# A change to a kernel

A Trainium2 kernel in raw Bass. Each change is traced through the code before it is run; then its result is given, and at the end why.

## The inputs

From the reference program:

~~~python
D_MODEL = 2048
BATCH = 1
SEQ = 512
DEPTH = 1
S5_WIDTH = D_MODEL // 4
S5_GROUP = 16
S5_GROUPS = S5_WIDTH // S5_GROUP
S5_STATE = 64
S5_DT_MIN = 1e-3
S5_DT_MAX = 1e-1
POOL_WIDTH = D_MODEL // 4
POOL_WINDOWS = (2, 4, 8, 16)
POOL_NGROUPS = len(POOL_WINDOWS)
POOL_GROUP = POOL_WIDTH // POOL_NGROUPS
GLA_HEADS = 4
GLA_V_WIDTH = D_MODEL // 2
GLA_K_WIDTH = GLA_V_WIDTH // 2
GLA_DK = GLA_K_WIDTH // GLA_HEADS
GLA_DV = GLA_V_WIDTH // GLA_HEADS
GLA_GATE_RANK = 16
GLA_TAU = 16.0
GLA_CHUNK = 64
MIX_WIDTH = S5_WIDTH + POOL_WIDTH + GLA_V_WIDTH
IN_SPLITS = (S5_WIDTH, POOL_WIDTH, GLA_K_WIDTH, GLA_K_WIDTH, GLA_V_WIDTH, GLA_GATE_RANK, GLA_V_WIDTH)
IN_WIDTH = sum(IN_SPLITS)
D_FF = 5632
CONV_WIDTH = 3
PLE_DIM = 256
EPS = 1e-6
kernel_name = "hymba_s5_pool_gla_hybrid"
~~~

The reference program's inputs, by name, type and shape:

~~~text
x: float32 [1, 512, 2048]
p: float32 [1, 1, 512, 256]
norm_mix_w: float32 [1, 2048]
w_in: float32 [1, 2048, 4112]
s5_a_re: float32 [1, 32, 64]
s5_a_im: float32 [1, 32, 64]
s5_log_dt: float32 [1, 32]
s5_b_re: float32 [1, 32, 64, 16]
s5_b_im: float32 [1, 32, 64, 16]
s5_c_re: float32 [1, 32, 16, 64]
s5_c_im: float32 [1, 32, 16, 64]
s5_d: float32 [1, 512]
s5_w_glu: float32 [1, 512, 512]
s5_b_glu: float32 [1, 512]
pool_w: float32 [1, 4, 128, 128]
pool_scale: float32 [1, 512]
gla_w_a2: float32 [1, 16, 512]
gla_b_a: float32 [1, 512]
gla_norm_w: float32 [1, 256]
w_out: float32 [1, 2048, 2048]
norm_ffn_w: float32 [1, 2048]
w_up: float32 [1, 2048, 11264]
conv_w: float32 [1, 3, 5632]
conv_b: float32 [1, 5632]
w_down: float32 [1, 5632, 2048]
norm_ple_w: float32 [1, 2048]
w_ple: float32 [1, 256, 2048]
w_pg: float32 [1, 2048, 2048]
final_norm_w: float32 [2048]
~~~

## The kernel

This version passes the check below. Parts that the changes do not touch are left out, as marked.

~~~python
from contextlib import ExitStack, contextmanager
import math
import concourse.bass as bass
from concourse import mybir
P = 128
SEQ = 512
D = 2048
KT = D // P
D_FF = 5632
FT = D_FF // P
QUARTERS = 4
QT = FT // QUARTERS
PLE_KT = 2
# ... lines 14 to 17 left out
PAIRS = 16
STATES = 64
POOL_TILES = 4
HEADS = 4
CHUNK = 64
CHUNKS = SEQ // CHUNK
DV = 256
RANK = 16
N_U, N_Q, N_K, N_G, N_V, N_POOL, N_R = 0, 4, 8, 12, 13, 21, 25
IN_TILES = 33
OUT0 = IN_TILES
FFN0 = OUT0 + KT
UP = 2 * QT
PER_QUARTER = UP + KT
PLE0 = FFN0 + QUARTERS * PER_QUARTER
# ... lines 33 to 45 left out
TWO_PI = 2.0 * math.pi
INV_2PI = 1.0 / TWO_PI
PI2_A = 6.28125
PI2_B = round((TWO_PI - PI2_A) * 2 ** 20) / 2 ** 20
PI2_C = TWO_PI - PI2_A - PI2_B
TO_INT = 1.5 * 2.0 ** 23
TO_2_16 = 1.5 * 2.0 ** 7
SIN_SCALE = 6.283185
# ... lines 54 to 60 left out
        self.sem, self.at, self.n = sem, 0, 0
# ... lines 62 to 67 left out
def repeat(eng, times, **per):
    start = {k: c.at for k, (c, _) in per.items()}
    seen = {k: c.n for k, (c, _) in per.items()}
    with eng.Fori(0, times) as i:
        for k, (c, m) in per.items():
            c.at = start[k] + i * m
        yield i
    for k, (c, m) in per.items():
        assert c.n - seen[k] == m, (k, c.n - seen[k], m)
        c.at, c.n = start[k] + times * m, seen[k] + times * m
def build(nc, A):
    with ExitStack() as ctx:
        def sb(name, shape, dt=F32, where=ctx):
            return where.enter_context(nc.sbuf_tensor(name, shape, dt))
        def sem(name):
            return ctx.enter_context(nc.semaphore(name))
        xs_hi = sb("xs_hi", [P, KT, SEQ], F32R)
        xs_lo = sb("xs_lo", [P, KT, SEQ], F32R)
# ... lines 86 to 88 left out
        Y = sb("Y", [P, KT, SEQ])
# ... lines 90 to 94 left out
        def par(name, i=0, n=1):
            if isinstance(i, int):
                return params[:, PC[name] + i:PC[name] + i + n]
            return params[:, bass.ds(i + PC[name], n)]
        mix = ExitStack()
        QKV = sb("QKV", [P, KT, SEQ], where=mix)
# ... lines 101 to 107 left out
        CM = sb("CM", [P, 2, PAIRS, 32], where=s5)
        s5s = sb("s5s", [P, 17, PAIRS], where=s5)
# ... lines 110 to 125 left out
        mix.close()
        outp = ExitStack()
# ... lines 128 to 136 stand in the diff
        conv_in = sb("conv_in", [P, SEQ + 2])
        conv_acc = sb("conv_acc", [P, SEQ])
        silu_g = sb("silu_g", [P, SEQ])
        val = sb("val", [P, SEQ])
        sq = sb("sq", [P, SEQ])
        ss = sb("ss", [P, SEQ])
        cos_t = [Y[:, 8 + b, :] for b in range(2)]
        sin_t = [Y[:, 10 + b, :] for b in range(2)]
        v_re = [Y[:, 12 + b, :] for b in range(2)]
        v_im = [Y[:, 14 + b, :] for b in range(2)]
        B_in = [QKV[:, 8 + c, :] for c in range(2)]
        B_bar = [QKV[:, 10 + c, :] for c in range(2)]
        B_prod = QKV[:, 12, :]
# ... lines 150 to 152 left out
        glu_gate = [Y[:, 9, :], Y[:, 10, :], Y[:, 11, :], Y[:, 15, :]]
        window = [Y[:, 12, :], Y[:, 13, :]]
# ... lines 155 to 161 stand in the diff
        sq_used = sem("sq_used")
        s5_in = sem("s5_in")
# ... lines 164 to 167 left out
        p_in = sem("p_in")
        w_in = [sem(f"w_landed{s}") for s in range(2)]
        hi_made = sem("hi_made")
        lo_made = sem("lo_made")
        tile_done = sem("tile_done")
        evacuated = sem("evacuated")
        xs_hi_made = sem("xs_hi_made")
        xs_lo_made = sem("xs_lo_made")
        ones_set = sem("ones_set")
        squared = sem("squared")
        sum_spread = sem("sum_spread")
        var_made = sem("var_made")
        root_made = sem("root_made")
# ... lines 181 to 187 stand in the diff
        cm_made = sem("cm_made")
        trig_made = sem("trig_made")
# ... lines 190 to 236 left out
        mid_lo_made = sem("mid_lo_made")
        p_hi_made = sem("p_hi_made")
        p_lo_made = sem("p_lo_made")
# ... lines 240 to 247 left out
        h_made = sem("h_made")
        step_turns = sem("step_turns")
        turns_made = sem("turns_made")
        diag_made = sem("diag_made")
# ... lines 252 to 254 left out
        lo_begun = sem("lo_begun")
        scaled = sem("scaled")
# ... lines 257 to 262 stand in the diff
        def landed(eng, c, e=0):
            eng.wait_ge(w_in[c % 2], (e + c // 2 + 1) * 16)
        def in_width(n):
            return W_G if n == N_G else W_FULL
        def in_bank(n):
            return n if n < 4 else n % 2
# ... lines 269 to 272 left out
        def _(sp):
# ... lines 274 to 277 left out
            for n in range(IN_TILES):
                src = A["w_in_g"] if n == N_G else A["w_in"][n - (n > N_G)]
# ... lines 280 to 297 left out
                if n == HEAD_SLOT + 2:
                    sp.wait_ge(states_made, PAIRS)
                    sp.dma_start(Y[:, 12:16, :], A["w_glu"]).then_inc(glu_in, 16)
                if n == HEAD_SLOT + 5:
                    sp.wait_ge(glu_done, 4)
                    sp.dma_start(w_pool, A["w_pool"]).then_inc(wpool_in, 16)
            for s in range(2):
                weights(OUT0 + s, 0, A["w_out"][s], W_FULL)
# ... lines 306 to 311 stand in the diff
            with sp.Fori(0, QUARTERS) as q:
                with sp.Fori(0, QT) as i:
                    for s in range(2):
                        weights(FFN0 + s, q * HALF_Q + i, A["w_up"][q * UP + 2 * i + s], W_FULL)
# ... lines 316 to 324 stand in the diff
                for s in range(2):
                    weights(PG0 + s, i, A["w_pg"][2 * i + s], W_FULL)
            for t in range(KT):
                from_pool = t % 3 == 2 and t // 3 < POOL_OUT
                j = t // 3 if from_pool else POOL_OUT + t - min((t + 1) // 3, POOL_OUT)
                sp.wait_ge(*((out_pool_made, j + 1) if from_pool else (out_made, j + 1 - POOL_OUT)))
                sp.dma_start(A["out"][:, j, :], Y[:, j, :]).then_inc(written, 16)
            sp.wait_ge(written, 16 * KT)
        @block.tensor
        def _(pe):
            def product(out, w_h, w_l, x_h, x_l, first, last):
# ... lines 336 to 348 stand in the diff
                nc.tensor.matmul(out[:], ones[:], src, start=True, stop=True).then_inc(sum_spread, 1)
            def sum_tokens(n_squares, parts, out, done):
                if n_squares:
                    pe.wait_ge(sq_used, n_squares)
                for j in range(4):
                    for e, src in enumerate(parts):
                        m = nc.tensor.matmul(out[:, j:j + 1], src[:, j * P:(j + 1) * P], ones[:, 0:1],
                                             start=e == 0, stop=e == len(parts) - 1)
                m.then_inc(done, 1)
# ... lines 358 to 389 left out
            def glu(j):
                if j == 0:
                    pe.wait_ge(gelu_made, S5_TILES)
                    pe.wait_ge(glu_in, 16)
                if j == 1:
                    pe.wait_ge(logits_out, 1)
                if j == 2:
                    pe.wait_ge(sc_masked, 1)
                if j == 3:
                    pe.wait_ge(glu_sig, 3)
                for k in range(S5_TILES):
                    m = nc.tensor.matmul(bank[(6, 7, 5, 5)[j]][:], Y[:, 12 + k, j * P:(j + 1) * P], Y[:, k, :],
                                         start=k == 0, stop=k == S5_TILES - 1)
                m.then_inc(glu_done, 1)
# ... lines 404 to 460 left out
            def head_o(h):
# ... lines 462 to 464 left out
                for e in range(2):
                    es = slice(e * P, (e + 1) * P)
                    for j in range(4):
                        nc.tensor.matmul(bank[6 + e][:, j * P:(j + 1) * P], v_tok[:, j, es], sc[:, j, :],
                                         start=True, stop=False, skip_group_check=True)
                        for c in (2 * j, 2 * j + 1):
                            if c >= 1:
                                ts = slice(c * CHUNK, (c + 1) * CHUNK)
# ... lines 473 to 482 left out
            for n in range(IN_TILES):
                pe.wait_ge(*((lo_begun, 1) if n == 0 else (lo_made, n + 1)))
                if n >= 4:
                    pe.wait_ge(evacuated, n - 1)
                def before(k, n=n):
                    if n == 0:
# ... lines 489 to 498 stand in the diff
                            glu(3)
                        if n in (HEAD_SLOT + 5, HEAD_SLOT + 7):
                            mix_pool(n - HEAD_SLOT - 4)
                        if n in norm_slot:
                            head_norm(norm_slot.index(n))
                    if k == KT - 4 and n in norm_slot:
# ... lines 505 to 511 stand in the diff
                    read_states(n - READ_SLOT)
                if BU_SLOT <= n < BU_SLOT + PAIRS:
                    bu(n - BU_SLOT)
                s = n - HEAD_SLOT
                if s >= 3 and s % 2 == 1:
# ... lines 517 to 529 stand in the diff
                    mix_pool(s - 4)
            for n in (OUT0, OUT0 + 1):
                pe.wait_ge(lo_made, n + 1)
                pe.wait_ge(evacuated, n - 1)
                def before(k, n=n):
                    if n == OUT0:
                        pe.wait_ge(xs_lo_made, KT + k + 1)
                tile(n % 2, bank[n % 2][:], xs_hi, xs_lo, KT, before)
            with pe.Fori(1, KT // 2) as i:
# ... lines 539 to 563 stand in the diff
                slot = (PLE0 + s) % 2
# ... lines 565 to 574 left out
            with pe.Fori(0, KT // 2) as i:
                for s in range(2):
                    pe.wait_ge(lo_made, 2 * i + (PG0 + s + 1))
# ... lines 578 to 584 stand in the diff
            link_count = Count(a_link)
            def link(ins):
                act.wait_ge(a_link, link_count.inc(ins))
            def w_half(c, e=0, width=W_FULL, used=0):
                landed(act, c, e)
                act.wait_ge(tile_done, 2 * e + (c - 1 - used))
# ... lines 591 to 594 left out
            def x_half(k, gain=None):
                scale = 1.0 if gain is None else par(gain, k)
                nc.scalar.activation(xs_hi[:, k, :], Y[:, k, :], ACT.Identity, scale=scale).then_inc(xs_hi_made, 1)
            def square(src, used, made):
                act.wait_ge(evacuated, made)
                act.wait_ge(sq_used, used)
                nc.scalar.activation(sq[:], src, ACT.Square).then_inc(squared, 1)
# ... lines 602 to 650 left out
            def gate_glu(j):
                act.wait_ge(glu_done, j + 1)
                nc.scalar.activation(glu_gate[j], bank[(6, 7, 5, 5)[j]][:], ACT.Sigmoid,
                                     bias=par("b_glu", j)).then_inc(glu_sig, 1)
            def silu_r(k):
# ... lines 656 to 661 stand in the diff
                    x_half(k, "mix")
                if g == 0:
                    landed(act, 0)
                    for half in range(2):
                        hs = slice(half * D // 2, (half + 1) * D // 2)
# ... lines 667 to 684 stand in the diff
            nc.scalar.activation(rstd[:], bank[7][:], ACT.Copy).then_inc(rstd_made, 1)
            for n in range(2, IN_TILES):
# ... lines 687 to 715 left out
                if s in (5, 7, 9):
# ... lines 717 to 727 stand in the diff
                elif k < 8:
# ... lines 729 to 732 left out
            with act.Fori(0, KT // 2 - 1) as i:
# ... lines 734 to 745 stand in the diff
                e = q * HALF_Q + i
                f = q * QT + i
                w_half(FFN0 + 2, e, width)
                act.wait_ge(conv_made, f + 1)
                nc.scalar.activation(silu_g[:], conv_acc[:], ACT.Silu).then_inc(silu_made, 1)
                act.wait_ge(mid_made, f + 1)
                dst = mid_hi[:, i, :] if isinstance(i, int) else mid_hi[:, bass.ds(i, 1), :]
                nc.scalar.activation(dst, val[:], ACT.Copy).then_inc(mid_hi_made, 1)
                w_half(FFN0 + 3, e, width)
            with act.Fori(0, QUARTERS) as q:
                with act.Fori(0, QT - 1) as i:
                    up_pair(q, i, W_FULL)
                up_pair(q, QT - 1, W_DOWN)
                with act.Fori(0, KT // 2 - 1) as i:
                    for s in range(2):
                        w_half(FFN0 + UP + 2 + s, q * HALF_Q + i, W_DOWN)
                        square(Y[:, bass.ds(2 * i + s, 1), :], KT * q + 2 * i + (2 * KT + s),
                               PER_QUARTER * q + 2 * i + (FFN0 + UP + s + 1))
# ... lines 764 to 773 stand in the diff
                    landed(act, PG0)
                    act.wait_ge(ple_done, PLE_PER)
                    nc.scalar.activation(w_hi[PG0 % 2][:], w_raw[PG0 % 2][:], ACT.Copy).then_inc(hi_made, 1)
                act.wait_ge(ple_done, k + 1)
                nc.scalar.activation(ple[:, k, :], bank[3 + k % 4][:], ACT.Copy).then_inc(ple_out, 1)
            w_first(PG0 + 1)
            root(2, rstd[:], val[:])
            def gate(i, s, last):
# ... lines 782 to 788 left out
                src = Y[:, j, :] if isinstance(i, int) else Y[:, bass.ds(j, 1), :]
# ... lines 790 to 801 left out
        def _(dve):
            tt, ts, stt = nc.vector.tensor_tensor, nc.vector.tensor_scalar, nc.vector.scalar_tensor_tensor
            links = Count(v_link)
            def link(ins):
                dve.wait_ge(v_link, links.inc(ins))
            def w_rest(c, e=0, width=W_FULL):
                dve.wait_ge(hi_made, 2 * e + (c + 1))
                tt(w_lo[c % 2][:, 0:width], w_raw[c % 2][:, 0:width], w_hi[c % 2][:, 0:width].bitcast(F32),
                   ALU.subtract).then_inc(lo_made, 1)
            def x_rest(k, stage, gain=None):
                dve.wait_ge(xs_hi_made, stage * KT + k + 1)
                hi = xs_hi[:, k, :].bitcast(F32)
                if gain is None:
                    ins = tt(xs_lo[:, k, :], Y[:, k, :], hi, ALU.subtract)
                else:
                    ins = stt(xs_lo[:, k, :], Y[:, k, :], par(gain, k), hi, ALU.mult, ALU.subtract)
                ins.then_inc(xs_lo_made, 1)
            def add_square(n):
                dve.wait_ge(squared, n + 1)
                tt(ss[:], ss[:], sq[:], ALU.add).then_inc(sq_used, 1)
                dve.wait_ge(sq_used, n + 1)
# ... lines 823 to 828 left out
            def rms(n, spread, v):
                dve.wait_ge(sum_spread, n + 1)
                ts(v, spread[:], 1.0 / D, EPS, ALU.mult, ALU.add).then_inc(var_made, 1)
# ... lines 832 to 840 stand in the diff
                   y.unsqueeze(2).to_broadcast([P, 4, P]), ALU.mult).then_inc(diag, 1)
            def evacuate(n):
                dve.wait_ge(tile_done, n + 1)
                m = RANK if n == N_G else P
                if n < N_Q:
                    dst = Y[:, n, :]
                elif n < N_G:
                    dst = QKV[:, n - N_Q, :]
                elif n == N_G:
                    dst = g_lr[:]
                elif n < N_POOL:
                    dst = QKV[:, 8 + n - N_V, :]
                elif n < N_R:
                    dst = Y[:, 4 + n - N_POOL, :]
                else:
                    if n == N_R + 4:
                        dve.wait_ge(pooled, POOL_TILES)
                    if n == N_R + 6:
# ... lines 859 to 913 stand in the diff
                link(stt(turns[:], iota_t[:], col[1], turns[:], ALU.mult, ALU.subtract))
                link(stt(turns[:], iota_t[:], col[2], turns[:], ALU.mult, ALU.add))
                ts(turns[:], turns[:], 0.5, -0.5, ALU.min, ALU.max).then_inc(turns_made, 1)
            def rotate_scan(i):
# ... lines 918 to 923 stand in the diff
                tt(re, b_re, cos, ALU.mult)
# ... lines 925 to 973 left out
                ins.then_inc(S_made, 1)
# ... lines 975 to 980 stand in the diff
                    m = stt(o, o, par("gla_w", e), bank[2][:], ALU.mult, ALU.mult)
# ... lines 982 to 986 left out
            def scale_pool(g):
                dve.wait_ge(pool_mixed, g + 1)
# ... lines 989 to 994 stand in the diff
                if g == 0:
                    for half in range(2):
                        dve.wait_ge((hi_begun, hi_made)[half], 1)
                        hs = slice(half * D // 2, (half + 1) * D // 2)
                        tt(w_lo[0][:, hs], w_raw[0][:, hs], w_hi[0][:, hs].bitcast(F32),
                           ALU.subtract).then_inc((lo_begun, lo_made)[half], 1)
            w_rest(1)
            for k in range(KT):
                dve.wait_ge(squared, k + 1)
                tt(x_ss, x_ss, x_sq[k % 2], ALU.add).then_inc(sq_used, 1)
# ... lines 1005 to 1015 stand in the diff
            for n in range(2, IN_TILES):
# ... lines 1017 to 1022 left out
                if s in (5, 7):
# ... lines 1024 to 1032 stand in the diff
                    dve.wait_ge(sc_zeroed, 1)
                if s in (0, 2, 4, 6):
# ... lines 1035 to 1042 left out
                    add_skip((n - READ_SLOT) // 4)
                if s in (0, 2, 4, 6):
# ... lines 1045 to 1064 stand in the diff
                out = bank[(OUT0 + s) % 2][:] if isinstance(i, int) else bank[(OUT0 + s) % 2][:].unsqueeze(1)
# ... lines 1066 to 1083 stand in the diff
                e, f = q * HALF_Q + i, q * QT + i
                n = PER_QUARTER * q + 2 * i
                dve.wait_ge(tile_done, n + (FFN0 + 1))
                tt(conv_in[:, 2:], bank[FFN0 % 2][:], rstd[:], ALU.mult).then_inc(evacuated, 1)
                dve.wait_ge(evacuated, n + (FFN0 + 1))
# ... lines 1089 to 1108 left out
            def add_down(q, i, s, follow, width):
# ... lines 1110 to 1115 left out
                else:
                    y, out = Y[:, bass.ds(j, 1), :], out.unsqueeze(1)
                tt(y, y, out, ALU.add).then_inc(evacuated, 1)
                w_rest(follow, q * HALF_Q + (i if width == W_DOWN else 0), width)
                add_square(KT * q + j + 2 * KT)
            with repeat(dve, QUARTERS, links=(links, 2 * QT + 1)) as q:
                with repeat(dve, QT - 1, links=(links, 2)) as i:
                    up_pair(q, i, W_FULL)
                link(nc.vector.memset(ss[:], 0.0))
                up_pair(q, QT - 1, W_DOWN)
                with repeat(dve, KT // 2 - 1, links=(links, 0)) as i:
                    for s in range(2):
# ... lines 1128 to 1136 stand in the diff
                    w_rest(PG0)
# ... lines 1138 to 1144 stand in the diff
                if follow is not None:
                    w_rest(*follow)
                if isinstance(i, int):
                    y, g, v, gate = Y[:, j, :], ple[:, j, :], val[:], conv_acc[:]
                else:
                    y, g = Y[:, bass.ds(j, 1), :], ple[:, bass.ds(j, 1), :]
                    v, gate = val[:].unsqueeze(1), conv_acc[:].unsqueeze(1)
# ... lines 1152 to 1164 stand in the diff
            for j in range(POOL_OUT, KT):
# ... lines 1166 to 1175 stand in the diff
                if i >= 1:
# ... lines 1177 to 1186 left out
            for g in range(POOL_TILES):
                pool.wait_ge(evacuated, N_POOL + g + 1)
                z = Y[:, 4 + g, :]
                src = z
# ... lines 1191 to 1238 left out
    def blocks(a):
        b = np.zeros((2, STATES, PAIRS, 2, 16), a.dtype)
        for g in range(2):
            b[g, :, :, g, :] = a[g::2].transpose(1, 0, 2)
        return b.reshape(P, 1, PAIRS, 32)
# ... lines 1244 to 1260 left out
    A = {n: nc.dram_tensor(f"in_{n}", arrays[n].shape, mybir.dt.from_np(arrays[n].dtype), kind="ExternalInput").ap()
         for n in INPUTS}
# ... lines 1263 to 1267 left out
~~~

## The check

Each version is built for the chip and then run in the instruction-level simulator with its race detector on. The run must end, and the outputs must be finite and agree with the reference within bounds. A version can fail by a data race, a semaphore race, a deadlock, NaN or inf, wrong values, a read of memory that it has not written, or a refusal by the build. The simulator fills memory that was never written with NaN and refuses most reads of bytes that still belong to an earlier tile.

## Change 1, to the kernel above

~~~diff
--- before.py
+++ after.py
@@ -128,9 +128,10 @@
         x_res = sb("x_res", [P, KT, SEQ], where=outp)
         outp.close()
         pg = ExitStack()
+        ple = sb("ple", [P, KT, SEQ], where=pg)
         p_hi = sb("p_hi", [P, PLE_KT, SEQ], F32R, pg)
         p_lo = sb("p_lo", [P, PLE_KT, SEQ], F32R, pg)
-        ple = sb("ple", [P, KT, SEQ], where=pg)
+        p_raw = sb("p_raw", [P, PLE_KT, SEQ], where=pg)
         pg.close()
         mid_hi = sb("mid_hi", [P, QT, SEQ], F32R)
         mid_lo = sb("mid_lo", [P, QT, SEQ], F32R)
@@ -155,7 +156,6 @@
         w_pool = Y[:, 14, :]
         k_tail = k_tok[:].rearrange("p j t -> p (j t)")
         x_diag = QKV[:, 5, :]
-        p_raw = [conv_acc, silu_g]
         bank = [ctx.enter_context(nc.psum_tensor(f"bank{b}", [P, SEQ], F32)) for b in range(8)]
         params_in = sem("params_in")
         x_in = [sem(f"x_in{g}") for g in range(4)]
@@ -181,7 +181,10 @@
         rstd_made = sem("rstd_made")
         dt_made = sem("dt_made")
         exp_in = sem("exp_in")
+        size_made = sem("size_made")
         step_trig = sem("step_trig")
+        inverse_made = sem("inverse_made")
+        step_split = sem("step_split")
         bbar_made = sem("bbar_made")
         b_turned = sem("b_turned")
         bt_made = sem("bt_made")
@@ -257,6 +260,7 @@
         copied = sem("copied")
         hi_begun = sem("hi_begun")
         decay_made = sem("decay_made")
+        front_read = sem("front_read")
         out_pool_made = sem("out_pool_made")
         W_FULL, W_G, W_DOWN = D, KT * RANK, QT * P
         HALF_Q = PER_QUARTER // 2
@@ -306,6 +310,7 @@
             sp.wait_ge(y_gla_made, 2 * HEADS)
             for g in range(4):
                 sp.dma_start(x_res[:, 4 * g:4 * g + 4, :], A["x"][:, 4 * g:4 * g + 4, :]).then_inc(xres_in[g], 16)
+            sp.dma_start(p_raw[:], A["p"]).then_inc(p_in, 16)
             with sp.Fori(1, KT // 2) as i:
                 for s in range(2):
                     weights(OUT0 + s, i, A["w_out"][2 * i + s], W_FULL)
@@ -316,9 +321,6 @@
                 with sp.Fori(0, KT // 2) as i:
                     for s in range(2):
                         weights(FFN0 + UP + s, q * HALF_Q + i, A["w_down"][q * KT + 2 * i + s], W_DOWN)
-            sp.wait_ge(mid_lo_made, FT)
-            for k in range(PLE_KT):
-                sp.dma_start(p_raw[k][:], A["p"][:, k, :]).then_inc(p_in, 16)
             for s in range(2):
                 weights(PLE0 + s, 0, A["w_ple"][s], W_FULL)
             with sp.Fori(0, KT // 2) as i:
@@ -336,13 +338,15 @@
                 nc.tensor.matmul(out, w_h, x_h, start=first, stop=False)
                 nc.tensor.matmul(out, w_h, x_l, start=False, stop=False)
                 return nc.tensor.matmul(out, w_l, x_h, start=False, stop=last)
-            def tile(slot, out, x_h, x_l, kts, before=None, m=P):
+            def tile(slot, out, x_h, x_l, kts, before=None, m=P, front=False):
                 for k in range(kts):
                     if before is not None:
                         before(k)
                     ks = slice(k * m, (k + 1) * m)
                     last = product(out, w_hi[slot][:, ks], w_lo[slot][:, ks], x_h[:, k, :], x_l[:, k, :],
                                    k == 0, k == kts - 1)
+                    if front and k == kts // 2 - 1:
+                        last.then_inc(front_read, 1)
                 last.then_inc(tile_done, 1)
             def spread_sum(n_squares, src, out):
                 pe.wait_ge(sq_used, n_squares)
@@ -489,10 +493,10 @@
                         if k == KT // 2:
                             pe.wait_ge(lo_made, 1)
                         pe.wait_ge(xs_lo_made, k + 1)
-                    if n == 2 and k == 4:
+                    if n == 2 and k == 8:
                         pe.wait_ge(ones_set, 1)
                         sum_tokens(KT, [x_ss], bank[7], sum_spread)
-                    if n == 2 and k == 10:
+                    if n == 3 and k == 1:
                         spread(diag_made, 1, x_diag, bank[7], rstd_spread)
                     if k == KT // 2:
                         if n == HEAD_SLOT + 3:
@@ -505,7 +509,7 @@
                         h = norm_slot.index(n)
                         spread(o_diag, h + 1, QKV[:, h, :], bank[2], o_spread)
                 m = RANK if n == N_G else P
-                tile(n % 2, bank[in_bank(n)][0:m, :], xs_hi, xs_lo, KT, before, m)
+                tile(n % 2, bank[in_bank(n)][0:m, :], xs_hi, xs_lo, KT, before, m, front=n == IN_TILES - 1)
                 if n == 3:
                     turn_b()
                 if READ_SLOT <= n < READ_SLOT + PAIRS:
@@ -517,13 +521,13 @@
                     head_o((s - 3) // 2)
                 if s in (0, 2, 4, 6):
                     head_logits(s // 2)
+                if s == 1:
+                    glu(0)
+                    glu(1)
                 if s in (1, 3, 5, 7):
                     head_turn((s - 1) // 2)
                 if s in (2, 4, 6, 8):
                     head_kv((s - 2) // 2)
-                if s == 1:
-                    glu(0)
-                    glu(1)
                 if s == 2:
                     glu(2)
                 if s in (4, 6):
@@ -539,25 +543,37 @@
                 for s in range(2):
                     pe.wait_ge(lo_made, 2 * i + (OUT0 + s + 1))
                     pe.wait_ge(evacuated, 2 * i + (OUT0 + s - 1))
-                    tile((OUT0 + s) % 2, bank[(OUT0 + s) % 2][:], xs_hi, xs_lo, KT)
-            spread_sum(2 * KT, ss[:], bank[2])
-            with pe.Fori(0, QUARTERS) as q:
-                with pe.Fori(0, QT) as i:
-                    for s in range(2):
-                        n = PER_QUARTER * q + 2 * i + (FFN0 + s)
-                        pe.wait_ge(lo_made, n + 1)
-                        pe.wait_ge(evacuated, n - 1)
-                        before = (lambda k: pe.wait_ge(xs_lo_made, 2 * KT + k + 1)) if s == 0 else None
-                        tile((FFN0 + s) % 2, bank[(FFN0 + s) % 2][:], xs_hi, xs_lo, KT, before)
+                    tile((OUT0 + s) % 2, bank[(OUT0 + s) % 2][:], xs_hi, xs_lo, KT, front=s == 1)
+            def up_pair(q, i):
+                first = isinstance(i, int)
+                for s in range(2):
+                    n = PER_QUARTER * q + 2 * i + (FFN0 + s)
+                    pe.wait_ge(lo_made, n + 1)
+                    pe.wait_ge(evacuated, n - 1)
+                    def before(k, s=s):
+                        if s == 0:
+                            pe.wait_ge(xs_lo_made, 2 * KT + k + 1)
+                        if first and s == 0 and k == 6:
+                            spread_sum(2 * KT, ss[:], bank[2])
+                    tile((FFN0 + s) % 2, bank[(FFN0 + s) % 2][:], xs_hi, xs_lo, KT, before)
+            def down_tiles(q):
                 with pe.Fori(0, KT // 2) as i:
                     for s in range(2):
                         n = PER_QUARTER * q + 2 * i + (FFN0 + UP + s)
                         pe.wait_ge(lo_made, n + 1)
                         pe.wait_ge(evacuated, n - 1)
-                        def before(k, s=s, q=q):
+                        def before(k, s=s):
                             if s == 0 and k in (0, QT - 1):
                                 pe.wait_ge(mid_lo_made, QT * q + (QT - 1 if k == 0 else QT))
                         tile((FFN0 + UP + s) % 2, bank[(FFN0 + UP + s) % 2][:], mid_hi, mid_lo, QT, before)
+            up_pair(0, 0)
+            with pe.Fori(1, QT) as i:
+                up_pair(0, i)
+            down_tiles(0)
+            with pe.Fori(1, QUARTERS) as q:
+                with pe.Fori(0, QT) as i:
+                    up_pair(q, i)
+                down_tiles(q)
             pe.wait_ge(p_lo_made, PLE_KT)
             for s in range(2):
                 pe.wait_ge(lo_made, PLE0 + s + 1)
@@ -578,7 +594,8 @@
                     pe.wait_ge(evacuated, 2 * i + (PG0 - 2 + s - 1))
                     before = (lambda k: pe.wait_ge(xs_lo_made, 3 * KT + k + 1)) if s == 0 else None
                     tile((PG0 + s) % 2, bank[(PG0 + s) % 2][:], xs_hi, xs_lo, KT, before)
-            sum_tokens((3 + QUARTERS) * KT, [ss], bank[2], sum_spread)
+            pe.wait_ge(squared, (3 + QUARTERS) * KT)
+            sum_tokens((3 + QUARTERS) * KT - 1, [ss, sq], bank[2], sum_spread)
             spread(diag_made, 2, val[:], bank[2], rstd_spread)
         @block.scalar
         def _(act):
@@ -656,6 +673,7 @@
                 act.wait_ge(evacuated, N_R + k + 1)
                 nc.scalar.activation(Y[:, 8 + k, :], Y[:, 8 + k, :], ACT.Silu).then_inc(r_silu, 1)
             act.wait_ge(params_in, 16)
+            nc.scalar.activation(s5s[:, 0, :], par("log_dt", 0, PAIRS), ACT.Exp).then_inc(dt_made, 1)
             for g in range(4):
                 act.wait_ge(x_in[g], 16)
                 for k in range(X_GROUPS[g], X_GROUPS[g + 1]):
@@ -667,18 +685,17 @@
                         nc.scalar.activation(w_hi[0][:, hs], w_raw[0][:, hs],
                                              ACT.Copy).then_inc((hi_begun, hi_made)[half], 1)
             w_first(1)
+            act.wait_ge(exp_in, 1)
+            nc.scalar.activation(s5s[:, 3, :], s5s[:, 1, :], ACT.Exp).then_inc(size_made, 1)
             for k in range(KT):
                 if k >= 2:
                     act.wait_ge(sq_used, k - 1)
                 nc.scalar.activation(x_sq[k % 2], Y[:, k, :], ACT.Square).then_inc(squared, 1)
                 if k == KT // 2 - 1:
                     w_half(2)
-            nc.scalar.activation(s5s[:, 0, :], par("log_dt", 0, PAIRS), ACT.Exp).then_inc(dt_made, 1)
-            act.wait_ge(exp_in, 1)
-            nc.scalar.activation(s5s[:, 3, :], s5s[:, 1, :], ACT.Exp)
-            act.wait_ge(step_turns, 1)
-            nc.scalar.activation(s5s[:, 9, :], s5s[:, 6, :], ACT.Sin, scale=SIN_SCALE)
-            nc.scalar.activation(s5s[:, 10, :], s5s[:, 6, :], ACT.Sin, scale=math.pi).then_inc(step_trig, 1)
+                    act.wait_ge(step_turns, 1)
+                    nc.scalar.activation(s5s[:, 9, :], s5s[:, 6, :], ACT.Sin, scale=SIN_SCALE)
+                    nc.scalar.activation(s5s[:, 10, :], s5s[:, 6, :], ACT.Sin, scale=math.pi).then_inc(step_trig, 1)
             w_half(3)
             root(0, norm4[:, 1, :], norm4[:, 0, :])
             act.wait_ge(rstd_spread, 1)
@@ -717,11 +734,12 @@
                     silu_r(s - 5)
                     silu_r(s - 4)
             silu_r(6)
-            act.wait_ge(tile_done, IN_TILES)
+            act.wait_ge(front_read, 1)
             for k in range(KT):
-                if k == 4:
+                if k == KT // 2:
+                    act.wait_ge(tile_done, IN_TILES)
                     silu_r(7)
-                if k == KT // 2:
+                if k == KT - 4:
                     w_half(IN_TILES + 1)
                 if k < 4:
                     act.wait_ge(y_s5_made, 4)
@@ -734,12 +752,19 @@
                 for s in range(2):
                     w_half(OUT0 + 2 + s, i)
                     square(Y[:, bass.ds(2 * i + s, 1), :], 2 * i + (KT + s), 2 * i + (OUT0 + s + 1))
+            act.wait_ge(p_in, 16)
+            for k in range(PLE_KT):
+                nc.scalar.activation(p_hi[:, k, :], p_raw[:, k, :], ACT.Copy).then_inc(p_hi_made, 1)
             w_half(FFN0)
             square(Y[:, KT - 2, :], 2 * KT - 2, FFN0 - 1)
-            square(Y[:, KT - 1, :], 2 * KT - 1, FFN0)
+            act.wait_ge(front_read, KT // 2)
             for k in range(KT):
+                if k == KT // 2:
+                    act.wait_ge(tile_done, FFN0)
                 x_half(k, "ffn")
-                if k == KT // 2 - 1:
+                if k == KT // 2:
+                    square(Y[:, KT - 1, :], 2 * KT - 1, FFN0)
+                if k == KT - 4:
                     w_half(FFN0 + 1)
             root(1, rstd[:], val[:])
             def up_pair(q, i, width):
@@ -764,10 +789,6 @@
                 for s in range(2):
                     w_half(FFN0 + PER_QUARTER + s, q * HALF_Q)
                     square(Y[:, KT - 2 + s, :], KT * q + (3 * KT - 2 + s), PER_QUARTER * q + (FFN0 + PER_QUARTER - 1 + s))
-            act.wait_ge(p_in, 16 * PLE_KT)
-            act.wait_ge(tile_done, PLE0)
-            for k in range(PLE_KT):
-                nc.scalar.activation(p_hi[:, k, :], p_raw[k][:], ACT.Copy).then_inc(p_hi_made, 1)
             for k in range(KT):
                 x_half(k, "ple")
                 if k == 10:
@@ -832,9 +853,11 @@
                 dve.wait_ge(root_made, n + 1)
                 newton(rstd[:], v, spread[:]).then_inc(rstd_made, 1)
                 dve.wait_ge(rstd_made, n + 1)
-            def rms_small(src, scale, made, root, diag, n, dst):
+            def rms_small(src, scale, made, root, diag, n, dst, between=None):
                 v, y, t = norm4[:, 0, :], norm4[:, 1, :], norm4[:, 2, :]
                 ts(v, src[:, 0:4], scale, EPS, ALU.mult, ALU.add).then_inc(made, 1)
+                if between is not None:
+                    between()
                 dve.wait_ge(root, n)
                 link(newton(y, v, t))
                 tt(dst.rearrange("p (j t) -> p j t", t=P), ident[:].unsqueeze(1).to_broadcast([P, 4, P]),
@@ -859,55 +882,11 @@
                         dve.wait_ge(pool_mixed, POOL_TILES)
                     dst = Y[:, 8 + n - N_R, :]
                 tt(dst, bank[in_bank(n)][0:m, :], rstd[0:m, :], ALU.mult).then_inc(evacuated, 1)
-            def s5_constants():
-                a_re, a_im = par("a_re", 0, PAIRS), par("a_im", 0, PAIRS)
-                c = [s5s[:, k, :] for k in range(17)]
-                dve.wait_ge(dt_made, 1)
-                tt(c[1], a_re, c[0], ALU.mult).then_inc(exp_in, 1)
-                link(tt(c[2], a_im, c[0], ALU.mult))
-                link(ts(c[4], c[2], INV_2PI, TO_INT, ALU.mult, ALU.add))
-                link(ts(c[4], c[4], TO_INT, None, ALU.subtract))
-                link(stt(c[5], c[4], -PI2_A, c[2], ALU.mult, ALU.add))
-                link(stt(c[5], c[4], -PI2_B, c[5], ALU.mult, ALU.add))
-                link(stt(c[5], c[4], -PI2_C, c[5], ALU.mult, ALU.add))
-                link(ts(c[6], c[5], INV_2PI, 0.5, ALU.mult, ALU.min))
-                ts(c[6], c[6], -0.5, None, ALU.max).then_inc(step_turns, 1)
-                dve.wait_ge(step_turns, 1)
-                link(ts(c[7], c[6], TO_2_16, None, ALU.add))
-                link(ts(c[7], c[7], TO_2_16, None, ALU.subtract))
-                link(tt(c[8], c[6], c[7], ALU.subtract))
-                dve.wait_ge(step_trig, 1)
-                link(tt(c[10], c[10], c[10], ALU.mult))
-                link(ts(c[10], c[10], -2.0, 1.0, ALU.mult, ALU.add))
-                link(tt(c[11], c[3], c[10], ALU.mult))
-                link(tt(c[12], c[3], c[9], ALU.mult))
-                link(ts(c[11], c[11], -1.0, None, ALU.add))
-                link(tt(c[13], a_re, a_re, ALU.mult))
-                link(tt(c[14], a_im, a_im, ALU.mult))
-                link(tt(c[13], c[13], c[14], ALU.add))
-                link(nc.vector.reciprocal(c[13], c[13]))
-                link(tt(c[14], c[11], a_re, ALU.mult))
-                link(tt(c[15], c[12], a_im, ALU.mult))
-                link(tt(c[14], c[14], c[15], ALU.add))
-                link(tt(c[14], c[14], c[13], ALU.mult))
-                link(tt(c[15], c[12], a_re, ALU.mult))
-                link(tt(c[16], c[11], a_im, ALU.mult))
-                link(tt(c[15], c[15], c[16], ALU.subtract))
-                link(tt(c[15], c[15], c[13], ALU.mult))
-                dve.wait_ge(s5_in, 80)
-                def blocks(a):
-                    return a.rearrange("p (i c) -> p i c", c=32)
-                f = [c[14 + z].unsqueeze(2).to_broadcast([P, PAIRS, 32]) for z in range(2)]
-                link(tt(blocks(B_bar[0]), blocks(B_in[0]), f[0], ALU.mult))
-                link(tt(blocks(B_prod), blocks(B_in[1]), f[1], ALU.mult))
-                link(tt(B_bar[0], B_bar[0], B_prod, ALU.subtract))
-                link(tt(blocks(B_bar[1]), blocks(B_in[1]), f[0], ALU.mult))
-                link(tt(blocks(B_prod), blocks(B_in[0]), f[1], ALU.mult))
-                tt(B_bar[1], B_bar[1], B_prod, ALU.add).then_inc(bbar_made, 1)
-                ts(CM[:, 1, :, :], CM[:, 1, :, :], -1.0, None, ALU.mult).then_inc(cm_made, 1)
             def find_turns(i):
                 col = [s5s[:, k, i:i + 1] for k in (6, 7, 8)]
-                if i >= 1:
+                if i == 0:
+                    dve.wait_ge(step_split, 1)
+                else:
                     dve.wait_ge(trig_made, i)
                 link(ts(turns[:], iota_t[:], col[0], TO_INT, ALU.mult, ALU.add))
                 link(ts(turns[:], turns[:], TO_INT, None, ALU.subtract))
@@ -918,6 +897,8 @@
                 cos, sin, re, im = cos_t[i % 2], sin_t[i % 2], v_re[i % 2], v_im[i % 2]
                 b_re, b_im = bank[2 + 2 * (i % 2)][:], bank[3 + 2 * (i % 2)][:]
                 size = s5s[:, 3, i:i + 1].to_broadcast([P, SEQ])
+                if i == 0:
+                    dve.wait_ge(size_made, 1)
                 dve.wait_ge(trig_made, i + 1)
                 link(ts(cos, cos, -2.0, 1.0, ALU.mult, ALU.add))
                 dve.wait_ge(bu_made, i + 1)
@@ -975,6 +956,9 @@
             def head_rms(h):
                 dve.wait_ge(o_summed, h + 1)
                 rms_small(bank[2], 1.0 / DV, o_var, o_root, o_diag, h + 1, QKV[:, h, :])
+                if h == HEADS - 1:
+                    for k in range(KT // 4):
+                        x_rest(k, 1)
                 dve.wait_ge(o_spread, h + 1)
                 for e in range(2):
                     o = QKV[:, 8 + 2 * h + e, :]
@@ -989,6 +973,12 @@
                 ts(Y[:, 4 + g, :], bank[5][:], par("pscale", g), None, ALU.mult).then_inc(y_pool_made, 1)
             nc.vector.memset(ones[:], 1.0).then_inc(ones_set, 1)
             link(nc.vector.memset(x_ss, 0.0))
+            a_re, a_im, inverse, square = par("a_re", 0, PAIRS), par("a_im", 0, PAIRS), s5s[:, 13, :], s5s[:, 16, :]
+            dve.wait_ge(params_in, 16)
+            link(tt(inverse, a_re, a_re, ALU.mult))
+            link(tt(square, a_im, a_im, ALU.mult))
+            link(tt(inverse, inverse, square, ALU.add))
+            nc.vector.reciprocal(inverse, inverse).then_inc(inverse_made, 1)
             for g in range(4):
                 for k in range(X_GROUPS[g], X_GROUPS[g + 1]):
                     x_rest(k, 0, "mix")
@@ -1005,11 +995,9 @@
                 dve.wait_ge(sq_used, k + 1)
                 if k == KT // 2 - 1:
                     w_rest(2)
-            s5_constants()
-            w_rest(3)
+            dve.wait_ge(s5_in, 80)
             dve.wait_ge(sum_spread, 1)
-            dve.wait_ge(s5_in, 80)
-            rms_small(bank[7], 1.0 / D, var_made, root_made, diag_made, 1, x_diag)
+            rms_small(bank[7], 1.0 / D, var_made, root_made, diag_made, 1, x_diag, between=lambda: w_rest(3))
             dve.wait_ge(rstd_made, 1)
             evacuate(0)
             evacuate(1)
@@ -1024,9 +1012,14 @@
                     scale_pool(s - 4)
                 if s in (5, 7, 9, 10):
                     head_rms((s - 5) // 2 if s < 10 else 3)
+                if n == IN_TILES - 1:
+                    for k in range(KT // 4, KT // 2):
+                        x_rest(k, 1)
                 evacuate(n)
                 if s in (2, 4, 6, 8):
                     head_state((s - 2) // 2)
+                if s in (4, 6):
+                    scale_pool(s - 4)
                 if s == 0:
                     dve.wait_ge(y_added, 4)
                     nc.vector.memset(sc[:], 0.0).then_inc(sc_zeroed, 1)
@@ -1045,20 +1038,17 @@
                     head_scale(s // 2)
                 if s in (1, 3, 5, 7):
                     head_mask((s - 1) // 2)
-                if s in (4, 6):
-                    scale_pool(s - 4)
                 if s in (5, 7, 9):
                     gate_r(s - 5)
                     gate_r(s - 4)
-            for k in range(KT):
-                if k == 4:
+            for k in range(KT // 2, KT):
+                if k == KT - 2:
                     gate_r(6)
                     gate_r(7)
                 x_rest(k, 1)
-                if k == KT // 2 - 1:
-                    w_rest(IN_TILES + 1)
+            w_rest(IN_TILES + 1)
             link(nc.vector.memset(ss[:], 0.0))
-            def add_x(i, s, follow):
+            def add_x(i, s, follow, square=True):
                 j = 2 * i + s
                 dve.wait_ge(tile_done, j + (OUT0 + 1))
                 row = (lambda a: a[:, j, :]) if isinstance(i, int) else (lambda a: a[:, bass.ds(j, 1), :])
@@ -1066,18 +1056,25 @@
                 tt(row(Y), row(x_res), out, ALU.add).then_inc(evacuated, 1)
                 if follow is not None:
                     w_rest(*follow)
-                add_square(j + KT)
+                if square:
+                    add_square(j + KT)
             for g in range(4):
                 dve.wait_ge(xres_in[g], 16)
             with repeat(dve, KT // 2 - 1, links=(links, 0)) as i:
                 for s in range(2):
                     add_x(i, s, (OUT0 + 2 + s, i))
+            for k in range(PLE_KT):
+                dve.wait_ge(p_hi_made, k + 1)
+                tt(p_lo[:, k, :], p_raw[:, k, :], p_hi[:, k, :].bitcast(F32), ALU.subtract).then_inc(p_lo_made, 1)
             add_x(KT // 2 - 1, 0, (FFN0,))
-            add_x(KT // 2 - 1, 1, None)
-            for k in range(KT):
+            for k in range(KT // 2):
                 x_rest(k, 2, "ffn")
-                if k == KT // 2 - 1:
-                    w_rest(FFN0 + 1)
+            add_x(KT // 2 - 1, 1, None, square=False)
+            for k in range(KT // 2, KT):
+                x_rest(k, 2, "ffn")
+                if k == KT // 2 + 1:
+                    add_square(2 * KT - 1)
+            w_rest(FFN0 + 1)
             rms(1, bank[2], val[:])
             link(nc.vector.memset(conv_in[:], 0.0))
             def up_pair(q, i, width):
@@ -1128,9 +1125,6 @@
                         add_down(q, i, s, FFN0 + UP + 2 + s, W_DOWN)
                 for s in range(2):
                     add_down(q, KT // 2 - 1, s, FFN0 + PER_QUARTER + s, W_FULL)
-            for k in range(PLE_KT):
-                dve.wait_ge(p_hi_made, k + 1)
-                tt(p_lo[:, k, :], p_raw[k][:], p_hi[:, k, :].bitcast(F32), ALU.subtract).then_inc(p_lo_made, 1)
             for k in range(KT):
                 x_rest(k, 3, "ple")
                 if k == 10:
@@ -1138,7 +1132,7 @@
             w_rest(PG0 + 1)
             rms(2, bank[2], val[:])
             link(nc.vector.memset(ss[:], 0.0))
-            def add_gated(i, s, follow):
+            def add_gated(i, s, follow, square=True):
                 j = 2 * i + s
                 dve.wait_ge(tile_done, j + (PG0 - 2 + 1))
                 tt(conv_acc[:], bank[(PG0 + s) % 2][:], rstd[:], ALU.mult).then_inc(evacuated, 1)
@@ -1152,13 +1146,14 @@
                 dve.wait_ge(gate_made, j + 1)
                 link(tt(v, gate, g, ALU.mult))
                 tt(y, y, v, ALU.add).then_inc(h_made, 1)
-                dve.wait_ge(h_made, j + 1)
-                add_square(j + (2 + QUARTERS) * KT)
+                if square:
+                    dve.wait_ge(h_made, j + 1)
+                    add_square(j + (2 + QUARTERS) * KT)
             with repeat(dve, KT // 2 - 1, links=(links, 2)) as i:
                 for s in range(2):
                     add_gated(i, s, (PG0 + 2 + s, i))
             for s in range(2):
-                add_gated(KT // 2 - 1, s, None)
+                add_gated(KT // 2 - 1, s, None, square=s == 0)
             dve.wait_ge(sum_spread, 4)
             rms_small(bank[2], 1.0 / D, var_made, root_made, diag_made, 4, val[:])
             dve.wait_ge(copied, 1)
@@ -1166,10 +1161,59 @@
                 stt(Y[:, j, :], Y[:, j, :], par("final", j), rstd[:], ALU.mult, ALU.mult).then_inc(out_made, 1)
         @block.gpsimd
         def _(pool):
-            tt = nc.gpsimd.tensor_tensor
+            tt, ts = nc.gpsimd.tensor_tensor, nc.gpsimd.tensor_scalar
             links = Count(p_link)
             def link(ins):
                 pool.wait_ge(p_link, links.inc(ins))
+            def s5_constants():
+                a_re, a_im = par("a_re", 0, PAIRS), par("a_im", 0, PAIRS)
+                c = [s5s[:, k, :] for k in range(17)]
+                pool.wait_ge(params_in, 16)
+                pool.wait_ge(dt_made, 1)
+                tt(c[1], a_re, c[0], ALU.mult).then_inc(exp_in, 1)
+                link(tt(c[2], a_im, c[0], ALU.mult))
+                link(ts(c[4], c[2], INV_2PI, TO_INT, ALU.mult, ALU.add))
+                link(ts(c[4], c[4], TO_INT, None, ALU.subtract))
+                link(ts(c[12], c[4], -PI2_A, None, ALU.mult))
+                link(tt(c[5], c[12], c[2], ALU.add))
+                link(ts(c[12], c[4], -PI2_B, None, ALU.mult))
+                link(tt(c[5], c[12], c[5], ALU.add))
+                link(ts(c[12], c[4], -PI2_C, None, ALU.mult))
+                link(tt(c[5], c[12], c[5], ALU.add))
+                link(ts(c[6], c[5], INV_2PI, 0.5, ALU.mult, ALU.min))
+                ts(c[6], c[6], -0.5, None, ALU.max).then_inc(step_turns, 1)
+                pool.wait_ge(step_turns, 1)
+                link(ts(c[7], c[6], TO_2_16, None, ALU.add))
+                link(ts(c[7], c[7], TO_2_16, None, ALU.subtract))
+                tt(c[8], c[6], c[7], ALU.subtract).then_inc(step_split, 1)
+                pool.wait_ge(step_trig, 1)
+                pool.wait_ge(size_made, 1)
+                link(tt(c[10], c[10], c[10], ALU.mult))
+                link(ts(c[10], c[10], -2.0, 1.0, ALU.mult, ALU.add))
+                link(tt(c[11], c[3], c[10], ALU.mult))
+                link(tt(c[12], c[3], c[9], ALU.mult))
+                link(ts(c[11], c[11], -1.0, None, ALU.add))
+                pool.wait_ge(inverse_made, 1)
+                link(tt(c[14], c[11], a_re, ALU.mult))
+                link(tt(c[15], c[12], a_im, ALU.mult))
+                link(tt(c[14], c[14], c[15], ALU.add))
+                link(tt(c[14], c[14], c[13], ALU.mult))
+                link(tt(c[15], c[12], a_re, ALU.mult))
+                link(tt(c[16], c[11], a_im, ALU.mult))
+                link(tt(c[15], c[15], c[16], ALU.subtract))
+                link(tt(c[15], c[15], c[13], ALU.mult))
+                pool.wait_ge(s5_in, 80)
+                def blocks(a):
+                    return a.rearrange("p (i c) -> p i c", c=32)
+                f = [c[14 + z].unsqueeze(2).to_broadcast([P, PAIRS, 32]) for z in range(2)]
+                link(tt(blocks(B_bar[0]), blocks(B_in[0]), f[0], ALU.mult))
+                link(tt(blocks(B_prod), blocks(B_in[1]), f[1], ALU.mult))
+                link(tt(B_bar[0], B_bar[0], B_prod, ALU.subtract))
+                link(tt(blocks(B_bar[1]), blocks(B_in[1]), f[0], ALU.mult))
+                link(tt(blocks(B_prod), blocks(B_in[0]), f[1], ALU.mult))
+                tt(B_bar[1], B_bar[1], B_prod, ALU.add).then_inc(bbar_made, 1)
+                ts(CM[:, 1, :, :], CM[:, 1, :, :], -1.0, None, ALU.mult).then_inc(cm_made, 1)
+            s5_constants()
             for i in range(PAIRS):
                 cos, sin, re, im = cos_t[i % 2], sin_t[i % 2], v_re[i % 2], v_im[i % 2]
                 pool.wait_ge(scanned, i + 1)
~~~

### Trace

1. Hunks in order.
 - Allocation: `ple` moves to the front of `pg`, then `p_hi`, `p_lo` and a new `p_raw` [P,2,512]. The old alias `p_raw = [conv_acc, silu_g]` goes.
 - Semaphores: `size_made`, `inverse_made`, `step_split`, `front_read`.
 - SP: the `p_raw` load moves up behind the `x_res` loads, and its wait on `mid_lo_made` is dropped.
 - PE: `front` increments in `tile`; token sum at n=2 k=8, spread at n=3 k=1; `glu(0)`, `glu(1)` before `head_turn`; first up pair peeled with `spread_sum` at k=6; final sum over `[ss, sq]`.
 - ACT: early Exp and Sin; `front_read` waits; `p_hi` made before FFN.
 - DVE: `between` hook, `x_rest(k, 1)` earlier, `scale_pool` moved, `p_lo` made before FFN, last squares changed.
 - Pool: takes `s5_constants`; DVE computes `c[13]`.

2. S5 constants. ACT issues the Exp into `s5s[:,0,:]` after `params_in`. Pool waits `dt_made` 1, writes c[1] and increments `exp_in`; ACT then makes c[3] and `size_made`. Can ACT at k=7 of the squares hang on `step_turns`? Pool reaches it with only `params_in` and `dt_made`, both earlier. Pool's later `step_trig` comes from that same ACT point, and `inverse_made` from the DVE's opening lines. No cycle. Slot 16 is DVE scratch, then Pool's c[16]; `pool.wait_ge(inverse_made, 1)` stands between. Slot 12 scratch is rewritten only behind a `link`. All operands are SBUF, so Pool's lack of a PSUM port does not matter. `find_turns(0)` waits `step_split`, and `rotate_scan(0)` waits `size_made`.

3. First statistics. PE n=2 needs `lo_made` 3, given by `w_rest(2)` at k=7. At k=8 it waits `sq_used` 16, which DVE and ACT reach without tile 2. DVE then runs `ts(v, ...)`, `w_rest(3)`, the root wait and the diag. PE n=3 needs `lo_made` 4, already given by `between`, and at k=1 waits `diag_made` 1. ACT's `w_half(3)` needs `tile_done` 2. The chain ends without a loop.

4. `front_read`, first use. ACT waits 1, given after k=7 of tile 32, then overwrites xs_hi[0..7] while PE reads k=8..15. TensorE matmuls complete in program order, so the increment covers k=0..7. At k=8 ACT waits `tile_done` 33. DVE's `x_rest(0..3, 1)` inside `head_rms(3)` waits `xs_hi_made` 17..20. Can PE reach tile 32 by then? It needs `evacuated` 31. `HEAD_SLOT`'s value is left out, but `gate_r(s - 5)` at s=5 with N_R=25 fits 22, which puts s=10 at n=32, with tiles 0..31 evacuated. Then `x_rest(4..7)` precedes `evacuate(32)`, and ACT's `silu_r(7)` at k=8 comes after eight halves. At k=14 ACT needs the gated tiles, which DVE makes with `gate_r(6)`, `gate_r(7)` before its own `x_rest(14)`.

5. `front_read`, second use. Tile 32 gives 1; the loop i=1..7 with s=1 gives 7 more, so KT // 2 = 8 is reached inside tile 48. ACT: x_half 0..7, `tile_done` 49, x_half(8), square of Y[15], x_half(9) onward. DVE: x_rest 0..7, `add_x(7, 1)`, x_rest 8 and 9, `add_square(31)`. ACT's square needs `evacuated` 49 and `sq_used` 31, both present. PE in tile 49 waits at k=6 for `sq_used` 32, reached at DVE's k=9 and needing nothing of tile 49. `spread_sum` writes bank 2 while the open group is in bank 1, so no `has_written` bits are lost.

6. Final sum. DVE adds 111 squares; PE waits `squared` 112 and `sq_used` 111 and accumulates `ss` plus `sq`. No later square rewrites `sq` in the printed lines; lines 782 to 801 are left out.

7. Placement of `p_hi`, `p_lo`, `p_raw`. Each now lives from before FFN to the PLE product (`p_raw` to the making of `p_lo`). Which buffers share those bytes? `mix.close()`, `outp.close()` and `pg.close()` free their regions, so `x_res`, `ple` and `mid_hi` all start at the same base B. In KiB per partition: x_res B+0..32; ple B+0..32; p_hi B+32..36; p_lo B+36..40; p_raw B+40..44. After `pg.close()`: mid_hi is 11×512×4 = 22 KiB, B+0..22; mid_lo B+22..44. Could `mid_*` land elsewhere? Y, xs_hi and xs_lo take 96 KiB and six weight buffers of D floats (the halves `w_raw`, `w_hi`, `w_lo` for two slots) take 48. With mid's 44 and six 2 KiB buffers the sum is 200 of about 208 KiB, so a further 44 beneath mid does not fit. The overlap is real.

8. Follow the bytes. mid_lo[:, i, :] sits at B+22+2i: i=5,6 are `p_hi` k=0,1; i=7,8 are `p_lo` k=0,1; i=9,10 are `p_raw`. The old code made `p_hi` only after `act.wait_ge(tile_done, PLE0)`, when mid was dead. The new ACT writes `p_hi` before `w_half(FFN0)`, and DVE writes `p_lo` before `add_x(KT // 2 - 1, 0, (FFN0,))`. Then quarter 0 at i=5 writes mid_lo over `p_hi` k=0, and so on through i=8. Quarter 3 does it for the last time. Nothing rewrites `p_hi` or `p_lo` afterwards: both loops were removed from the late place. PE then passes `pe.wait_ge(p_lo_made, PLE_KT)`, long since satisfied, and multiplies `w_ple` by residuals of `mid`.

9. Would this be reported as a race first? DVE waited `p_hi_made` 2 and issued the `p_lo` work before any up pair, so ACT's read of `p_raw` and write of `p_hi` are ordered before DVE work that follows. The line writing `mid_lo` is left out (1089 to 1108), but `mid_hi` comes from `val`, DVE's chain, downstream of this point. PE reads `p_hi` after the down tiles, which waited `mid_lo_made` 44. Each pair is ordered; only the content is wrong. Is it non-finite? The bytes are written finite remainders, so neither NaN nor an unwritten read arises.

10. The early `p_raw` load at B+40..44 overwrites mix buffers, most of whose allocations at that offset are left out. It waits `y_gla_made` 8, after the last head's spread, so head matmuls and states are finished. Nothing printed contradicts that. `ple` at B+0..32 is written after `ple_done`, and PE's p operands at B+32 and above are not touched by it.

11. Weighing. Semaphore counts and the front/back split hold. The certain fault is that `mid_lo` overwrites `p_hi` and `p_lo` in every quarter before the PLE product reads them. `ple` would be built from tiny split remainders, so the gated per-layer contribution to `Y` nearly vanishes, and the output should be finite but off. A race on an unseen mix buffer is possible but less likely. The forecast is wrong values.

Verdict before the run: it gives wrong values (chance of passing: 5 in 100).

### Result

The version read memory that it had not written, or went out of bounds.

~~~text
RuntimeError: Attempt to read data for sbuf tensor p_hi (id: 45) accessed memory that's potentially conflicting with
  - mid_lo (line 81, 
~~~

## Trying a fix

Steps 7 and 8 found this fault. The message's `p_hi` (id 45) is read on bytes now belonging to `mid_lo` (line 81; cut there). No 8 KiB outside `mid` looks free, so p must be loaded and split after the quarters, with `p_raw` outside `mid_lo` too.

~~~diff
--- before.py
+++ after.py
@@ -132,5 +132,4 @@
         p_hi = sb("p_hi", [P, PLE_KT, SEQ], F32R, pg)
         p_lo = sb("p_lo", [P, PLE_KT, SEQ], F32R, pg)
-        p_raw = sb("p_raw", [P, PLE_KT, SEQ], where=pg)
         pg.close()
         mid_hi = sb("mid_hi", [P, QT, SEQ], F32R)
@@ -157,4 +156,5 @@
         k_tail = k_tok[:].rearrange("p j t -> p (j t)")
         x_diag = QKV[:, 5, :]
+        p_raw = [conv_acc, silu_g]
         bank = [ctx.enter_context(nc.psum_tensor(f"bank{b}", [P, SEQ], F32)) for b in range(8)]
         params_in = sem("params_in")
@@ -311,5 +311,4 @@
             for g in range(4):
                 sp.dma_start(x_res[:, 4 * g:4 * g + 4, :], A["x"][:, 4 * g:4 * g + 4, :]).then_inc(xres_in[g], 16)
-            sp.dma_start(p_raw[:], A["p"]).then_inc(p_in, 16)
             with sp.Fori(1, KT // 2) as i:
                 for s in range(2):
@@ -322,4 +321,7 @@
                     for s in range(2):
                         weights(FFN0 + UP + s, q * HALF_Q + i, A["w_down"][q * KT + 2 * i + s], W_DOWN)
+            sp.wait_ge(mid_lo_made, FT)
+            for k in range(PLE_KT):
+                sp.dma_start(p_raw[k][:], A["p"][:, k, :]).then_inc(p_in, 16)
             for s in range(2):
                 weights(PLE0 + s, 0, A["w_ple"][s], W_FULL)
@@ -753,7 +755,4 @@
                     w_half(OUT0 + 2 + s, i)
                     square(Y[:, bass.ds(2 * i + s, 1), :], 2 * i + (KT + s), 2 * i + (OUT0 + s + 1))
-            act.wait_ge(p_in, 16)
-            for k in range(PLE_KT):
-                nc.scalar.activation(p_hi[:, k, :], p_raw[:, k, :], ACT.Copy).then_inc(p_hi_made, 1)
             w_half(FFN0)
             square(Y[:, KT - 2, :], 2 * KT - 2, FFN0 - 1)
@@ -790,4 +789,8 @@
                     w_half(FFN0 + PER_QUARTER + s, q * HALF_Q)
                     square(Y[:, KT - 2 + s, :], KT * q + (3 * KT - 2 + s), PER_QUARTER * q + (FFN0 + PER_QUARTER - 1 + s))
+            act.wait_ge(p_in, 16 * PLE_KT)
+            act.wait_ge(tile_done, PLE0)
+            for k in range(PLE_KT):
+                nc.scalar.activation(p_hi[:, k, :], p_raw[k][:], ACT.Copy).then_inc(p_hi_made, 1)
             for k in range(KT):
                 x_half(k, "ple")
@@ -1064,7 +1067,4 @@
                 for s in range(2):
                     add_x(i, s, (OUT0 + 2 + s, i))
-            for k in range(PLE_KT):
-                dve.wait_ge(p_hi_made, k + 1)
-                tt(p_lo[:, k, :], p_raw[:, k, :], p_hi[:, k, :].bitcast(F32), ALU.subtract).then_inc(p_lo_made, 1)
             add_x(KT // 2 - 1, 0, (FFN0,))
             for k in range(KT // 2):
@@ -1126,4 +1126,7 @@
                 for s in range(2):
                     add_down(q, KT // 2 - 1, s, FFN0 + PER_QUARTER + s, W_FULL)
+            for k in range(PLE_KT):
+                dve.wait_ge(p_hi_made, k + 1)
+                tt(p_lo[:, k, :], p_raw[k][:], p_hi[:, k, :].bitcast(F32), ALU.subtract).then_inc(p_lo_made, 1)
             for k in range(KT):
                 x_rest(k, 3, "ple")
~~~

`p_raw` lands in `conv_acc` and `silu_g` after `mid_lo_made` 44. The p halves are written after `tile_done` PLE0, when no product needs `mid`, so nothing overwrites them before their read. `p_in` counts 32 for two loads, and space falls within `pg` by 4 KiB. The remaining risk lies behind the stop: the final sum over `ss` and `sq`, with left-out lines 782 to 801, has not yet been reached. Passing is likely. Chance of passing: 85 in 100.

The patched version passed the check.

The pass bears out the cause, though the patched version was not run on a chip. The patch cures the fault and gives up the early load and split of p. "After the quarters" is too strong: the load's own wait is for `mid_lo_made` 44, and it can go out before the last down tiles are done. That the split must come after them is unproven, for in the printed lines `conv_in` and `val` are idle from the last up pair to `rms(2, bank[2], val[:])`. That `conv_acc` and `silu_g` are no longer needed at `mid_lo_made` 44 rests on left-out lines 1089 to 1108; the starting kernel passed with the same wait. No hunk was tested alone.

## Why change 1 failed

The deciding rule, that most reads of bytes now holding another tensor's data are refused, comes from the check and the message. The starting kernel overlapped `pg` with `mid` too; `act.wait_ge(tile_done, PLE0)` protected it by delaying `p_hi` until `mid` was dead. A chip would be harmed by change 1 as well: PE would multiply `w_ple` by remainders of `mid`. That was not run.

The trace in hindsight. Steps 7 and 8 found the real overlap with the right offsets. Steps 9 and 11 went wrong in naming the outcome. Step 9 closed with "neither NaN nor an unwritten read arises", as if ordered, finite bytes were readable under any tensor's name. The stated check says that the simulator "refuses most reads of bytes that still belong to an earlier tile", and the read was refused before any output was compared. Wrong values would follow only with that checker absent.

Steps 10 and 11 left the early `p_raw` load over mix buffers as a possible second fault. No run shows it. The patched version loads p into `conv_acc` and `silu_g` after `sp.wait_ge(mid_lo_made, FT)`, so it does not have that load.

To carry over. When a change moves the writes of a buffer earlier, check which other allocations share its bytes and whether any of them is written there between the moved writes and the buffer's last read. Where one is, this simulator refuses most such reads under the old name before any value is compared, even if every access is ordered and finite.
